# A change to a kernel

A Trainium2 kernel in Tile for eight cores. Each change is traced through the code before it is run; then its result is given, and at the end why.

## The inputs

From the reference program:

~~~python
D_MODEL = 1024
BATCH = 1
SEQ = 512
DEPTH = 2
N_A = DEPTH // 2
N_B = DEPTH - N_A
CONV_WIDTH = 3
N_HEADS = 8
HEAD_DIM = 64
V_DIM = 2 * HEAD_DIM
D_FF = 4 * D_MODEL
Q_BLOCK = 128
EPS = 1e-6
NEG_INF = -1e30
kernel_name = "yoco_shortconv_diffattn_trunk"
_drawn_inputs = setup_float32
def setup_float32(seed: int = 0) -> dict:
    key = jax.random.key(0)
    ks = jax.random.split(key, 24)
    f32 = jnp.float32
    def nrm(k, shape, scale):
        return jax.random.normal(k, shape, f32) * scale
    def gain(k, shape):
        return 1.0 + 0.02 * jax.random.normal(k, shape, f32)
    D = D_MODEL
    return {
        "x": jax.random.normal(ks[0], (BATCH, SEQ, D), f32),
        "a_norm": gain(ks[1], (N_A, D)),
        "a_w_in": nrm(ks[2], (N_A, D, 3 * D), D ** -0.5),
        "a_conv": nrm(ks[3], (N_A, CONV_WIDTH, D), CONV_WIDTH ** -0.5),
        "a_w_out": nrm(ks[4], (N_A, D, D), D ** -0.5),
        "kv_norm": gain(ks[5], (D,)),
        "w_kv": nrm(ks[6], (D, N_HEADS * 2 * HEAD_DIM + N_HEADS * V_DIM), D ** -0.5),
        "k_norm": gain(ks[7], (HEAD_DIM,)),
        "b_norm": gain(ks[8], (N_B, D)),
        "w_q": nrm(ks[9], (N_B, D, N_HEADS * 2 * HEAD_DIM), D ** -0.5),
        "q_norm": gain(ks[10], (N_B, HEAD_DIM)),
        "lam_q1": nrm(ks[11], (N_B, HEAD_DIM), 0.1),
        "lam_k1": nrm(ks[12], (N_B, HEAD_DIM), 0.1),
        "lam_q2": nrm(ks[13], (N_B, HEAD_DIM), 0.1),
        "lam_k2": nrm(ks[14], (N_B, HEAD_DIM), 0.1),
        "sub_norm": gain(ks[15], (N_B, V_DIM)),
        "w_o": nrm(ks[16], (N_B, N_HEADS * V_DIM, D), (N_HEADS * V_DIM) ** -0.5),
        "mlp_norm": gain(ks[17], (DEPTH, D)),
        "w_up": nrm(ks[18], (DEPTH, D, D_FF), D ** -0.5),
        "w_down": nrm(ks[19], (DEPTH, D_FF, D), D_FF ** -0.5),
    }
def setup_float32(seed=0):
    import zlib
    import numpy as np
    out = dict(_drawn_inputs(seed))
    spreads = {}
    factors = {'kv_norm': 6.849,
     'k_norm': 8.0,
     'b_norm': 8.0,
     'q_norm': 8.0,
     'lam_k1': 3.357,
     'lam_q2': 3.85,
     'lam_k2': 5.641,
     'sub_norm': 8.0,
     'mlp_norm': 2.83}
    for name, (base, spread) in spreads.items():
        noise = np.random.default_rng([zlib.crc32(name.encode()), seed]).standard_normal(out[name].shape)
        drawn = base * np.exp(spread * noise) if base else spread * noise
        out[name] = __import__('jax').numpy.asarray(drawn.astype(out[name].dtype))
    for name, factor in factors.items():
        out[name] = (out[name] * factor).astype(out[name].dtype)
    return out
def setup_inputs():
    return {k: jnp.asarray(v).astype(jnp.bfloat16) for k, v in setup_float32(0).items()}
~~~

## The kernel

This version passes the check below.

~~~python
import math
from concourse import mybir
import concourse.bass as bass
ALU = mybir.AluOpType
AF = mybir.ActivationFunctionType
AX = mybir.AxisListType
BF = mybir.dt.bfloat16
F32 = mybir.dt.float32
FP = mybir.dt.float16
CORES = ("core_a", "core_b", "hbm")
GROUPS = [list(range(8))]
EPS = 1e-6
LAM_INIT = 0.8 - 0.6 * math.exp(-0.3 * 1)
NEG = -1e30
Q = 4
T = 128
D = 1024
RSC = 2.0 ** -4
BIAS = 4.0
WINDOW = 0.12
BANKS = 8
def input_shard_spec():
    return {
        "a_w_out": (None, None, CORES),
        "w_q": (None, None, CORES),
        "w_o": (None, None, CORES),
        "w_up": (None, None, CORES),
        "w_down": (None, CORES, None),
    }
class Step:
    __slots__ = ("eng", "dur", "r", "w", "banks", "fn", "q", "lat", "lp", "start", "end", "pre", "idx")
class Plan:
    def __init__(self):
        self.steps = []
    def add(self, eng, dur, r, w, fn, q=0, banks=(), lat=0.1, pre=0.0):
        s = Step()
        s.eng, s.dur, s.r, s.w, s.banks, s.fn, s.q, s.lat, s.pre = eng, dur, list(r), list(w), list(banks), fn, q, lat, pre
        s.start = s.end = None
        s.idx = len(self.steps)
        self.steps.append(s)
    def order(self):
        steps = self.steps
        writer = {}
        for s in steps:
            for k in s.w:
                assert k not in writer, k
                writer[k] = s
        deps = [[writer[k] for k in s.r] for s in steps]
        users = [[] for _ in steps]
        for s in steps:
            for d in deps[s.idx]:
                users[d.idx].append(s)
        touch = {}
        for s in steps:
            for b in s.banks:
                touch.setdefault(b, []).append(s)
        def path(s):
            if s.lp is None:
                s.lp = s.pre + s.dur + s.lat + max([path(u) for u in users[s.idx]], default=0.0)
            return s.lp
        for s in steps:
            s.lp = None
        for s in reversed(steps):
            path(s)
        prio = [s.lp + BIAS * (Q - 1 - s.q) for s in steps]
        free = {}
        bank_free = [0.0] * BANKS
        bank_of = {}
        left = [len(d) for d in deps]
        ready = [s for s in steps if left[s.idx] == 0]
        est = [0.0] * len(steps)
        done = []
        INF = 1e9
        while ready:
            cand = []
            for s in ready:
                t = max(est[s.idx], free.get(s.eng, 0.0))
                new = [b for b in s.banks if b not in bank_of]
                if new:
                    t = max(t, min(bank_free))
                if t < INF:
                    cand.append((t, -prio[s.idx], s))
            assert cand, "no bank"
            t0, _, s0 = min(cand, key=lambda c: (c[0], c[1]))
            t, _, s = min((c for c in cand if c[2].eng == s0.eng and c[0] <= t0 + WINDOW), key=lambda c: (c[1], c[0]))
            ready.remove(s)
            for b in s.banks:
                if b not in bank_of:
                    i = min(range(BANKS), key=lambda j: (bank_free[j] > t, -bank_free[j] if bank_free[j] <= t else 0))
                    bank_of[b] = i
                    bank_free[i] = INF
            s.start, s.end = t, t + s.dur
            free[s.eng] = s.end
            done.append(s)
            for b in s.banks:
                if all(x.start is not None for x in touch[b]):
                    bank_free[bank_of[b]] = max(x.end + x.lat for x in touch[b])
            for u in users[s.idx]:
                est[u.idx] = max(est[u.idx], s.end + s.lat + u.pre)
                left[u.idx] -= 1
                if left[u.idx] == 0:
                    ready.append(u)
        assert len(done) == len(steps)
        self.span = max(s.end for s in steps)
        return sorted(steps, key=lambda s: (s.start, s.idx))
def kernel(tc, ins, outs):
    nc = tc.nc
    pid = nc.partition_id()
    V, S, PE, G, SP = nc.vector, nc.scalar, nc.tensor, nc.gpsimd, nc.sync
    own = bass.ds(pid * 128, 128)
    P = Plan()
    with tc.sbuf_pool(name="const", bufs=1) as cp, \
         tc.sbuf_pool(name="wts", bufs=1) as wp, \
         tc.sbuf_pool(name="act", bufs=1) as ap, \
         tc.psum_pool(name="ps", bufs=BANKS) as pp:
        def bank(dt=F32):
            return pp.tile([128, 512 if dt == F32 else 1024], dt, name="bank", tag="bank")
        def per_q(nm, shape, dt, tag=None):
            return [ap.tile(shape, dt, name=f"{nm}{q}", **({"tag": f"{tag}{q}"} if tag else {})) for q in range(Q)]
        def kp(src):
            return src.rearrange("(k p) f -> p k f", p=128)
        xr = per_q("xr", [128, D], BF, tag="xr")
        win = wp.tile([128, 8, 3, 128], BF, name="win", tag="win")
        wo_a = wp.tile([128, 8, 128], BF, name="wo_a")
        wo_b = wp.tile([128, 8, 128], BF, name="wo_b")
        wup = [wp.tile([128, 8, 512], BF, name=f"wup{l}") for l in range(2)]
        wdn = [wp.tile([128, 4, D], BF, name=f"wdn{l}") for l in range(2)]
        wqkvf = wp.tile([128, 8, 384], FP, name="wqkvf")
        rowsN = cp.tile([8, 128], BF, name="rowsN")
        rowsA = cp.tile([8, 128], BF, name="rowsA")
        rowsB = cp.tile([32, 128], BF, name="rowsB")
        lamr = cp.tile([1, 4, 64], BF, name="lamr")
        SYNC = mybir.DependencyInfo(mybir.DependencyClass.Sync, mybir.DependencyReason.DATA)
        gates = {}
        def dma(out, in_, gate=None, eng=None):
            i = (eng or SP).dma_start(out=out, in_=in_)
            if gate is not None:
                tc.add_manual_dep(i.ins, gates[gate].ins.name, SYNC, reason="load order")
        ident = cp.tile([128, 128], FP, name="ident")
        identb = cp.tile([128, 128], BF, name="identb")
        identf = cp.tile([128, 128], F32, name="identf")
        maskn = cp.tile([128, 128], BF, name="maskn")
        onesb = cp.tile([128, 1], BF, name="onesb")
        onesr = cp.tile([1, 128], F32, name="onesr")
        zeros = cp.tile([128, 512], BF, name="zeros")
        epst = cp.tile([128, 1], F32, name="epst")
        gainN = cp.tile([128, 8], F32, name="gainN")
        gainA = cp.tile([128, 8], F32, name="gainA")
        gainB = cp.tile([128, 32], F32, name="gainB")
        qg = cp.tile([128, 2], F32, name="qg")
        subg = cp.tile([128, 1], F32, name="subg")
        neglam = cp.tile([128, 1], F32, name="neglam")
        lp = cp.tile([1, 2, 64], F32, name="lp")
        l2 = cp.tile([1, 2], F32, name="l2")
        l3 = cp.tile([1, 1], F32, name="l3")
        G_A = {"mlp0": gainA[:, 0:1], "mlp1": gainA[:, 1:2], "c0": gainA[:, 2:3], "c1": gainA[:, 3:4], "c2": gainA[:, 4:5]}
        u = ap.tile([128, 2 + Q * T], F32, name="u")
        kT = ap.tile([128, Q * T], FP, name="kT")
        vt = ap.tile([128, Q, 128], FP, name="vt")
        junk = [ap.tile([128, D], BF, name=f"junk{i}") for i in range(2)]
        xn = per_q("xn", [128, D], FP, tag="xn")
        xnT = per_q("xnT", [128, 8, T], FP, tag="xnT")
        ms0, lnx, r0, ir0, eph = (per_q(n, [128, 1], F32) for n in ("ms0_", "lnx", "r0_", "ir0_", "eph"))
        R0 = per_q("R0_", [128, T], F32)
        x0T = per_q("x0T", [128, T], FP)
        xg = [per_q(f"xg{i}_", [128, T], F32) for i in range(2)]
        vs, y, bs = per_q("vs", [128, T], F32, tag="vs"), per_q("y", [128, T], F32, tag="y"), per_q("bs", [128, T], F32)
        gmine, gall = per_q("gmine", [128, T], FP), per_q("gall", [128, 8, T], FP)
        XDT = (FP, FP, BF)
        xm = [per_q(f"xm{i}_", [128, T], XDT[i]) for i in range(3)]
        xa = [per_q(f"xa{i}_", [128, 8, T], XDT[i]) for i in range(3)]
        sq_ = [per_q(f"sq{i}_", [128, T], BF) for i in range(3)]
        sm_ = [per_q(f"ssm{i}_", [128, 1], F32) for i in range(3)]
        sa = [per_q(f"ssa{i}_", [128, 8, 1], F32) for i in range(3)]
        msx = [per_q(f"msx{i}_", [128, 1], F32) for i in range(3)]
        res = [per_q("res0_", [128, T], F32), xm[1], per_q("res2_", [128, T], F32)]
        PDT = (FP, BF)
        pa = [per_q(f"pa{i}_", [128, 8, T], PDT[i]) for i in range(2)]
        omine, oall = per_q("omine", [128, T], FP), per_q("oall", [128, 8, T], FP)
        xo = per_q("xo", [128, T], FP)
        fm, fa = per_q("fm", [128, 128], BF), per_q("fa", [128, 8, 128], BF)
        shared = [t for grp in (gall, oall, fa, *xa, *sa, *pa) for t in grp]
        late = {}
        def new(key, shape, dt, tag=None):
            nm = "_".join(str(k) for k in key)
            late[key] = ap.tile(shape, dt, name=nm, **({"tag": tag} if tag else {}))
            return late[key]
        NX = 11 * Q
        with tc.collective(replica_groups=GROUPS, shared_outs=[t[:] for t in shared], sems=NX) as cc:
            sems = list(cc.sems)
            def exchange(dst, src, pat="R p f -> S p R f", a2a=False):
                s = sems.pop()
                n = cc.remote_dma_broadcast_einops(dst[:], src[:], remote_sem=s,
                                                   **({"rearrange": pat} if a2a else {"repeat": pat}))
                cc.wait_inc(s, n, acquire=[dst[:]])
            def pe(dur, r, w, fn, q, banks):
                P.add("PE", dur, r, w, fn, q, banks, lat=0.12)
            def act(dur, r, w, fn, q, banks=()):
                P.add("ACT", dur, r, w, fn, q, banks, lat=0.15)
            def dve(dur, r, w, fn, q, banks=()):
                P.add("DVE", dur, r, w, fn, q, banks, lat=0.1)
            def xch(r, w, fn, q, small=False):
                P.add("X", 0.03 if small else 0.75, r, w, fn, q, lat=0.3, pre=0.5)
            def ld(dur, r, w, fn, q=0):
                P.add("X", dur, r, w, fn, q, lat=1.1, pre=1.15)
            B = {}
            E = mybir.EngineType
            region = tc.manual_schedule(engines={E.PE, E.Activation, E.DVE, E.Pool})
            region.__enter__()
            V.memset(rowsA[:], 0.0)
            V.memset(rowsB[:], 0.0)
            V.memset(epst[:], EPS)
            S.dma_start(out=rowsN[:], in_=ins["a_norm"][0].rearrange("(k p) -> k p", p=128))
            for b in range(3):
                SP.dma_start(out=xr[b][:], in_=ins["x"][0, b * 128:(b + 1) * 128, :])
            for j in (1, 2, 0):
                SP.dma_start(out=win[:, :, j, :], in_=kp(ins["a_w_in"][0][:, bass.ds(pid * 128 + j * 1024, 128)]))
                if j == 1:
                    SP.dma_start(out=rowsA[0:2, :], in_=ins["mlp_norm"][:, own])
                    SP.dma_start(out=rowsA[2:5, :], in_=ins["a_conv"][0][:, own])
            SP.dma_start(out=xr[3][:], in_=ins["x"][0, 384:512, :])
            SP.dma_start(out=wo_a[:], in_=kp(ins["a_w_out"][0]))
            S.preload_act_table_set("natural_log_exp_and_others")
            V.memset(identf[:], 1.0)
            G.affine_select(out=identf[:], in_=identf[:], pattern=[[-1, 128]], compare_op=ALU.is_equal, fill=0.0,
                            base=0, channel_multiplier=1)
            V.memset(zeros[:], 0.0)
            V.memset(maskn[:], 0.0)
            V.memset(onesb[:], 1.0)
            V.memset(onesr[:], 1.0)
            V.memset(u[:, 0:2], 0.0)
            V.memset(qg[:], 0.0)
            V.tensor_copy(out=identb[:], in_=identf[:])
            V.tensor_copy(out=ident[:], in_=identf[:])
            G.affine_select(out=maskn[:], in_=maskn[:], pattern=[[-1, 128]], compare_op=ALU.is_ge, fill=NEG,
                            base=0, channel_multiplier=1)
            wb = bank()
            for _ in range(9):
                PE.matmul(wb[:], lhsT=zeros[:, 0:128], rhs=zeros[:], start=True, stop=True)
            for key, t in (("x0", 2.8), ("x1", 3.6), ("x2", 4.5), ("x3", 9.9), ("wc", 6.2), ("wv", 7.7), ("wb", 9.15),
                           ("rowsN", 3.0), ("rowsA", 6.5), ("woa", 11.4)):
                P.add("at_" + key, 0.0, [], [key], None, 0, lat=t)
            P.add("PE", 5.0, [], ["warm"], None, 0, lat=0.0)
            def rows_T(key, out, rows, n):
                def f():
                    B[key] = bank(BF)
                    PE.transpose(B[key][:, 0:n], rows[:], identb[0:n, 0:n])
                pe(0.07, [key, "warm"], [key + "t"], f, 0, [key])
                act(0.06, [key + "t"], [key + "g"], lambda: S.copy(out[:], B[key][:, 0:n]), 0, [key])
            rows_T("rowsN", gainN, rowsN, 8)
            rows_T("rowsA", gainA, rowsA, 8)
            def load(key, out, in_, dur, gate=None):
                ld(dur, [gate] if gate else ["woa_q"], [key], lambda: dma(out, in_, gate))
            P.add("at_woa_q", 0.0, [], ["woa_q"], None, 0, lat=9.1)
            UG = {0: [None, None, None, ("g", 0)], 1: [("pm", 0, 0, 1), ("pm", 0, 0, 1), ("pm", 0, 1, 1), ("pm", 0, 1, 1)]}
            DG = {0: [("g", 1), ("g", 1), ("g", 2), ("xm", 0, 0)], 1: [("xm", 1, 0), ("xm", 1, 1), ("xm", 1, 1), ("pm", 0, 3, 1)]}
            def load_up(l):
                s = kp(ins["w_up"][l])
                for c in range(4):
                    load(("up", l, c), wup[l][:, 2 * c:2 * c + 2, :], s[:, 2 * c:2 * c + 2, :], 0.78, UG[l][c])
            def load_dn(l):
                s = kp(ins["w_down"][l])
                for c in range(4):
                    load(("dn", l, c), wdn[l][:, c, :], s[:, c, :], 0.78, DG[l][c])
            load_up(0)
            load_dn(0)
            wq = {}
            def load_qkv():
                src = (ins["w_q"][0], ins["w_kv"][:, own], ins["w_kv"][:, bass.ds(pid * 128 + 1024, 128)])
                gs = (("xm", 0, 1), ("xm", 0, 2), ("xm", 0, 3))
                for c in range(2):
                    for j in range(3):
                        def f(c=c, j=j, g=gs[j]):
                            if not wq:
                                wq["t"] = wp.tile([128, 8, 384], BF, name="wqkv", tag="win")
                            dma(wq["t"][:, 4 * c:4 * c + 4, j * 128:(j + 1) * 128], kp(src[j])[:, 4 * c:4 * c + 4, :], g)
                        ld(0.75, [gs[j]], [("wq", c, j)], f, 0)
            load_qkv()
            load_up(1)
            load("wob", wo_b[:], kp(ins["w_o"][0]), 1.46, ("pm", 0, 2, 1))
            load_dn(1)
            def rows_late():
                SP.dma_start(out=rowsB[0:8, :], in_=ins["kv_norm"][:].rearrange("(k p) -> k p", p=128))
                SP.dma_start(out=rowsB[8:16, :], in_=ins["b_norm"][0].rearrange("(k p) -> k p", p=128))
                SP.dma_start(out=rowsB[16:17, :], in_=ins["sub_norm"][:, :])
                for c in range(2):
                    SP.dma_start(out=rowsB[17:18, c * 64:(c + 1) * 64], in_=ins["q_norm"][:, :])
                    SP.dma_start(out=rowsB[18:19, c * 64:(c + 1) * 64],
                                 in_=ins["k_norm"][:].rearrange("(o d) -> o d", o=1))
                for n, nm in enumerate(("lam_q1", "lam_k1", "lam_q2", "lam_k2")):
                    SP.dma_start(out=lamr[:, n, :], in_=ins[nm][:, :])
            P.add("X", 0.1, [("g", 1)], ["rowsB"], rows_late, 0, lat=6.0, pre=1.0)
            rows_T("rowsB", gainB, rowsB, 32)
            def small_consts():
                for c in range(2):
                    sl = slice(c * 64, (c + 1) * 64)
                    V.tensor_scalar(out=qg[sl, c:c + 1], in0=gainB[sl, 17:18], scalar1=gainB[sl, 18:19], scalar2=0.125,
                                    op0=ALU.mult, op1=ALU.mult)
                V.tensor_scalar(out=subg[:], in0=gainB[:, 16:17], scalar1=1.0 - LAM_INIT, scalar2=None, op0=ALU.mult)
                V.tensor_tensor(out=lp[:, 0, :], in0=lamr[:, 0, :], in1=lamr[:, 1, :], op=ALU.mult)
                V.tensor_tensor(out=lp[:, 1, :], in0=lamr[:, 2, :], in1=lamr[:, 3, :], op=ALU.mult)
                V.tensor_reduce(out=l2[:], in_=lp[:], axis=AX.X, op=ALU.add)
            def lam_mm():
                B["lam"] = bank()
                PE.matmul(B["lam"][:, 0:1], lhsT=onesr[:], rhs=l3[:], start=True, stop=True)
            dve(1.0, ["rowsBg"], ["qg", "l2"], small_consts, 1)
            act(0.1, ["l2"], ["l2e"], lambda: S.activation(l2[:], l2[:], AF.Exp), 1)
            dve(0.13, ["l2e"], ["l3"], lambda: V.tensor_scalar(
                out=l3[:], in0=l2[:, 1:2], scalar1=l2[:, 0:1], scalar2=-LAM_INIT, op0=ALU.subtract, op1=ALU.add), 1)
            pe(0.3, ["l3"], ["lamp"], lam_mm, 1, ["lam"])
            dve(0.1, ["lamp"], ["lam"], lambda: V.tensor_copy(out=neglam[:], in_=B["lam"][:, 0:1]), 1, ["lam"])
            for k in range(8):
                act(0.2, ["rowsBg", ("wq", k // 4, 0)], [("fq", k)], lambda k=k: S.activation(
                    wqkvf[:, k, 0:128], wq["t"][:, k, 0:128], AF.Copy, scale=gainB[:, 8 + k:9 + k]), 0)
                dve(0.2, ["rowsBg", ("wq", k // 4, 1), ("wq", k // 4, 2)], [("fk", k)], lambda k=k: V.tensor_scalar(
                    out=wqkvf[:, k, 128:384], in0=wq["t"][:, k, 128:384], scalar1=gainB[:, k:k + 1], scalar2=None,
                    op0=ALU.mult), 0)
            def front(q):
                xb = xr[q]
                def sq_act():
                    S.activation(junk[0][:], xb[:], AF.Square, scale=1.0 / 32, accum_out=ms0[q][:])
                def sq_dve():
                    V.scalar_tensor_tensor(out=junk[1][:], in0=xb[:], scalar=1.0 / D, in1=xb[:], op0=ALU.mult,
                                           op1=ALU.mult, accum_out=ms0[q][:])
                (dve if q == 1 else act)(1.1 if q == 1 else 1.04, [f"x{q}"], [("ms0", q)], sq_dve if q == 1 else sq_act, q)
                act(0.19, [("ms0", q)], [("lnx", q)], lambda: S.activation(lnx[q][:], ms0[q][:], AF.Ln, bias=epst[:]), q)
                act(0.1, [("lnx", q)], [("r0", q)], lambda: S.activation(r0[q][:], lnx[q][:], AF.Exp, scale=-0.5), q)
                dve(0.4, [("r0", q)], [("xn", q)], lambda: V.tensor_scalar(
                    out=xn[q][:], in0=xb[:], scalar1=r0[q][:], scalar2=None, op0=ALU.mult), q)
                def tr(j):
                    t = B["xt", q, j] = bank(FP)
                    for k in range(4):
                        kk = 4 * j + k
                        PE.transpose(t[:, k * T:(k + 1) * T], xn[q][:, kk * 128:(kk + 1) * 128], ident[:])
                def ev0():
                    V.tensor_tensor(out=xnT[q][:, 0:4, :], in0=B["xt", q, 0][:, 0:512].rearrange("p (k t) -> p k t", k=4),
                                    in1=gainN[:, 0:4].unsqueeze(2).to_broadcast([128, 4, T]), op=ALU.mult)
                def ev1():
                    for k in range(4):
                        S.activation(xnT[q][:, 4 + k, :], B["xt", q, 1][:, k * T:(k + 1) * T], AF.Copy,
                                     scale=gainN[:, 4 + k:5 + k])
                for j in range(2):
                    pe(0.27, [("xn", q), "warm"], [("xt", q, j)], lambda j=j: tr(j), q, [("xt", q, j)])
                dve(0.6, [("xt", q, 0), "rowsNg"], [("xnT", q, 0)], ev0, q, [("xt", q, 0)])
                act(1.0, [("xt", q, 1), "rowsNg"], [("xnT", q, 1)], ev1, q, [("xt", q, 1)])
                def r0_mm():
                    B["r0", q] = bank()
                    PE.matmul(B["r0", q][:, 0:T], lhsT=r0[q][:].to_broadcast([128, 128]), rhs=identf[:], start=True,
                              stop=True)
                pe(0.26, [("r0", q), "warm"], [("r0p", q)], r0_mm, q, [("r0", q)])
                act(0.16, [("r0p", q)], [("R0", q)], lambda: S.copy(R0[q][:], B["r0", q][:, 0:T]), q, [("r0", q)])
                def own_tr():
                    B["own", q] = bank(FP)
                    PE.transpose(B["own", q][:, 0:T], xn[q][:, own], ident[:])
                pe(0.07, [("xn", q)], [("own", q)], own_tr, q, [("own", q)])
                act(0.16, [("own", q)], [("x0T", q)], lambda: S.copy(x0T[q][:], B["own", q][:, 0:T]), q, [("own", q)])
                act(0.25, [("x0T", q), "rowsAg"], [("xg", 0, q)], lambda: S.activation(
                    xg[0][q][:], x0T[q][:], AF.Copy, scale=G_A["mlp0"]), q)
                act(0.1, [("lnx", q)], [("ir0", q)], lambda: S.activation(ir0[q][:], lnx[q][:], AF.Exp, scale=0.5), q)
                act(0.1, [("lnx", q)], [("eph0", q)], lambda: S.activation(eph[q][:], lnx[q][:], AF.Exp, scale=-1.0), q)
                dve(0.07, [("eph0", q)], [("eph", q)], lambda: V.tensor_scalar(
                    out=eph[q][:], in0=eph[q][:], scalar1=EPS, scalar2=None, op0=ALU.mult), q)
                def in_mm(j, slot):
                    if slot != 1:
                        B["in", q, slot // 2] = bank()
                    o = B["in", q, slot // 2][:, (slot % 2) * T:(slot % 2 + 1) * T]
                    for k in range(8):
                        PE.matmul(o, lhsT=win[:, k, j, :], rhs=xnT[q][:, k, :], start=k == 0, stop=k == 7)
                xs = [("xnT", q, 0), ("xnT", q, 1)]
                pe(0.54, xs + ["wc"], [("c", q)], lambda: in_mm(1, 0), q, [("in", q, 0)])
                pe(0.54, xs + ["wv", ("c", q)], [("v", q)], lambda: in_mm(2, 1), q, [("in", q, 0)])
                pe(0.54, xs + ["wb"], [("b", q)], lambda: in_mm(0, 2), q, [("in", q, 1)])
                cv = lambda: B["in", q, 0]
                o = 2 + q * T
                act(0.16, [("v", q)], [("vs", q)], lambda: S.copy(vs[q][:], cv()[:, T:2 * T]), q, [("in", q, 0)])
                dve(0.2, [("vs", q)], [("u", q)], lambda: V.tensor_tensor(
                    out=u[:, o:o + T], in0=cv()[:, 0:T], in1=vs[q][:], op=ALU.mult), q, [("in", q, 0)])
                prev = [("u", q - 1)] if q else []
                dve(0.2, [("u", q), "rowsAg"], [("y0", q)], lambda: V.tensor_scalar(
                    out=y[q][:], in0=u[:, o:o + T], scalar1=G_A["c2"], scalar2=None, op0=ALU.mult), q)
                dve(0.3, [("y0", q)] + prev, [("y1", q)], lambda: V.scalar_tensor_tensor(
                    out=y[q][:], in0=u[:, o - 1:o - 1 + T], scalar=G_A["c1"], in1=y[q][:], op0=ALU.mult, op1=ALU.add), q)
                dve(0.3, [("y1", q)], [("y2", q)], lambda: V.scalar_tensor_tensor(
                    out=y[q][:], in0=u[:, o - 2:o - 2 + T], scalar=G_A["c0"], in1=y[q][:], op0=ALU.mult, op1=ALU.add), q)
                dve(0.2, [("b", q), ("R0", q)], [("bs", q)], lambda: V.tensor_tensor(
                    out=bs[q][:], in0=B["in", q, 1][:, 0:T], in1=R0[q][:], op=ALU.mult), q, [("in", q, 1)])
                def g():
                    gates["g", q] = V.tensor_tensor(out=gmine[q][:], in0=bs[q][:], in1=y[q][:], op=ALU.mult)
                dve(0.2, [("bs", q), ("y2", q)], [("g", q)], g, q)
                xch([("g", q)], [("G", q)], lambda: exchange(gall[q], gmine[q]), q)
            def stats(i, q, dep):
                act(0.2, [dep], [("sq", i, q)], lambda: S.activation(sq_[i][q][:], res[i][q][:], AF.Square), q)
                def mm():
                    B["st", i, q] = bank()
                    PE.matmul(B["st", i, q][:, 0:1], lhsT=sq_[i][q][:], rhs=onesb[:], start=True, stop=True)
                pe(0.05, [("sq", i, q)], [("stp", i, q)], mm, q, [("st", i, q)])
                dve(0.07, [("stp", i, q)], [("sm", i, q)], lambda: V.tensor_copy(
                    out=sm_[i][q][:], in_=B["st", i, q][:, 0:1]), q, [("st", i, q)])
                xch([("sm", i, q)], [("S", i, q)], lambda: exchange(sa[i][q], sm_[i][q]), q, small=True)
            def mean_square(i, q):
                ms = msx[i][q]
                V.tensor_reduce(out=ms[:], in_=sa[i][q][:].rearrange("p r b -> p b r"), axis=AX.X, op=ALU.add)
                V.scalar_tensor_tensor(out=ms[:], in0=ms[:], scalar=1.0 / D, in1=eph[q][:], op0=ALU.mult, op1=ALU.add)
            def out_proj(i, q, w, wkey, src, skey, res_in, rkeys, rg, g):
                def mm():
                    B["op", i, q] = bank()
                    for k in range(8):
                        PE.matmul(B["op", i, q][:, 0:T], lhsT=w[:, k, :], rhs=src[q][:, k, :], start=k == 0, stop=k == 7)
                pe(0.54, [skey, wkey], [("opp", i, q)], mm, q, [("op", i, q)])
                def pay():
                    gates["xm", i, q] = V.scalar_tensor_tensor(
                        out=xm[i][q][:], in0=B["op", i, q][:, 0:T], scalar=g, in1=rg[q][:], op0=ALU.mult, op1=ALU.add)
                dve(0.28, [("opp", i, q)] + rkeys, [("xm", i, q)], pay, q, [("op", i, q)])
                xch([("xm", i, q)], [("X", i, q)], lambda: exchange(xa[i][q], xm[i][q]), q)
                dve(0.2, [("opp", i, q)] + rkeys, [("res", i, q)], lambda: V.tensor_tensor(
                    out=res[i][q][:], in0=B["op", i, q][:, 0:T], in1=res_in[:], op=ALU.add), q, [("op", i, q)])
                stats(i, q, ("res", i, q))
            def mlp(l, i, q):
                def up(j):
                    z = B["up", l, q, j] = bank()
                    for mm in range(2):
                        m = 2 * j + mm
                        for k in range(8):
                            PE.matmul(z[:, mm * T:(mm + 1) * T], lhsT=wup[l][:, k, m * 128:(m + 1) * 128],
                                      rhs=xa[i][q][:, k, :], start=k == 0, stop=k == 7)
                def relu(j):
                    if ("r", l, q) not in late:
                        new(("r", l, q), [128, 512], FP, tag=f"r{q}")
                    S.activation(late["r", l, q][:, 256 * j:256 * j + 256], B["up", l, q, j][:, 0:256], AF.Relu, scale=RSC)
                def square(j):
                    if ("a", l, q) not in late:
                        new(("a", l, q), [128, 512], PDT[l], tag=f"a{q}")
                    r = late["r", l, q][:, 256 * j:256 * j + 256]
                    V.tensor_tensor(out=late["a", l, q][:, 256 * j:256 * j + 256], in0=r, in1=r, op=ALU.mult)
                for j in range(2):
                    pe(1.06, [("X", i, q)] + [("up", l, c) for c in range(4)], [("up_", l, q, j)], lambda j=j: up(j), q,
                       [("up", l, q, j)])
                    act(0.27, [("up_", l, q, j)], [("r", l, q, j)], lambda j=j: relu(j), q, [("up", l, q, j)])
                    dve(0.2, [("r", l, q, j)], [("a", l, q, j)], lambda j=j: square(j), q)
                def down(j):
                    z = B["dn", l, q, j] = bank()
                    a = late["a", l, q]
                    for mm in range(4):
                        m = 4 * j + mm
                        for k in range(4):
                            PE.matmul(z[:, mm * T:(mm + 1) * T], lhsT=wdn[l][:, k, m * 128:(m + 1) * 128],
                                      rhs=a[:, k * T:(k + 1) * T], start=k == 0, stop=k == 3)
                def evac(j):
                    if ("pm", l, q) not in late:
                        new(("pm", l, q), [128, 8, T], PDT[l], tag=f"xnT{q}")
                    o = late["pm", l, q][:, 4 * j:4 * j + 4, :].rearrange("p m t -> p (m t)")
                    if j:
                        gates["pm", l, q, j] = S.copy(o, B["dn", l, q, j][:])
                    else:
                        gates["pm", l, q, j] = V.tensor_copy(out=o, in_=B["dn", l, q, j][:])
                for j in range(2):
                    pe(1.06, [("a", l, q, 0), ("a", l, q, 1)] + [("dn", l, c) for c in range(4)], [("dn_", l, q, j)],
                       lambda j=j: down(j), q, [("dn", l, q, j)])
                    (act if j else dve)(0.48 if j else 0.6, [("dn_", l, q, j)], [("pm", l, q, j)], lambda j=j: evac(j), q,
                                        [("dn", l, q, j)])
                xch([("pm", l, q, 0), ("pm", l, q, 1)], [("PA", l, q)],
                    lambda: exchange(pa[l][q], late["pm", l, q], "R p S f -> S p R f", a2a=True), q)
                def ms():
                    mean_square(i, q)
                    V.reciprocal(out=msx[i][q][:], in_=msx[i][q][:])
                def ms_mm():
                    B["ms", l, q] = bank()
                    PE.matmul(B["ms", l, q][:, 0:T], lhsT=msx[i][q][:].to_broadcast([128, 128]), rhs=identf[:], start=True,
                              stop=True)
                def r2():
                    t = new(("r2", l, q), [128, T], F32, tag=f"vs{q}")
                    V.scalar_tensor_tensor(out=t[:], in0=B["ms", l, q][:, 0:T], scalar=RSC ** -2, in1=R0[q][:],
                                           op0=ALU.mult, op1=ALU.mult)
                dve(0.6, [("S", i, q), ("eph", q)], [("ms", l, q)], ms, q)
                pe(0.27, [("ms", l, q)], [("msp", l, q)], ms_mm, q, [("ms", l, q)])
                dve(0.28, [("msp", l, q), ("R0", q)], [("r2", l, q)], r2, q, [("ms", l, q)])
                def sum_mm():
                    B["sum", l, q] = bank()
                    for r in range(8):
                        PE.matmul(B["sum", l, q][:, 0:T], lhsT=(ident if l == 0 else identb)[:], rhs=pa[l][q][:, r, :],
                                  start=r == 0, stop=r == 7)
                def scaled():
                    t = new(("t2", l, q), [128, T], F32, tag=f"y{q}")
                    V.tensor_tensor(out=t[:], in0=B["sum", l, q][:, 0:T], in1=late["r2", l, q][:], op=ALU.mult)
                pe(0.54, [("PA", l, q)], [("sum", l, q)], sum_mm, q, [("sum", l, q)])
                dve(0.2, [("sum", l, q), ("r2", l, q)], [("t2", l, q)], scaled, q, [("sum", l, q)])
            def mlp0_out(q):
                def add():
                    gates["xm", 1, q] = V.tensor_tensor(out=xm[1][q][:], in0=late["t2", 0, q][:], in1=res[0][q][:],
                                                        op=ALU.add)
                dve(0.2, [("t2", 0, q), ("res", 0, q)], [("xm", 1, q)], add, q)
                xch([("xm", 1, q)], [("X", 1, q)], lambda: exchange(xa[1][q], xm[1][q]), q)
                act(0.25, [("xm", 1, q), "rowsAg"], [("xg", 1, q)], lambda: S.activation(
                    xg[1][q][:], xm[1][q][:], AF.Copy, scale=G_A["mlp1"]), q)
                stats(1, q, ("xm", 1, q))
            def attention(q):
                n = (q + 1) * 128
                rx, ep, s4 = (ap.tile([128, c], F32, name=f"{nm}{q}") for nm, c in (("rx", 1), ("ep", 1), ("s4", 4)))
                sqk = ap.tile([128, 256], F32, name=f"sqk{q}")
                qr = ap.tile([128, 128], FP, name=f"qr{q}")
                kn = ap.tile([128, 2, 64], FP, name=f"kn{q}")
                qT = ap.tile([128, 2, 128], FP, name=f"qT{q}")
                mx, sx = (ap.tile([128, 2], F32, name=f"{nm}{q}") for nm in ("mx", "sx"))
                nl, e0, so = (ap.tile([128, 1], F32, name=f"{nm}{q}") for nm in ("nl", "e0_", "so"))
                on = ap.tile([128, 128], FP, name=f"on{q}")
                def scales():
                    mean_square(1, q)
                    V.tensor_scalar(out=ep[:], in0=msx[1][q][:], scalar1=EPS, scalar2=None, op0=ALU.mult)
                dve(0.55, [("S", 1, q), ("eph", q)], [("ep", q)], scales, q)
                act(0.1, [("ep", q)], [("rx0", q)], lambda: S.activation(rx[:], msx[1][q][:], AF.Ln), q)
                act(0.1, [("rx0", q)], [("rx", q)], lambda: S.activation(rx[:], rx[:], AF.Exp, scale=-0.5), q)
                def qkv():
                    B["z", q] = bank()
                    for k in range(8):
                        PE.matmul(B["z", q][:, 0:384], lhsT=xa[1][q][:, k, :], rhs=wqkvf[:, k, :], start=k == 0,
                                  stop=k == 7)
                pe(1.35, [("X", 1, q)] + [(f, k) for k in range(8) for f in ("fq", "fk")], [("z", q)], qkv, q, [("z", q)])
                z = lambda: B["z", q]
                act(0.27, [("z", q)], [("sqk", q)], lambda: S.activation(sqk[:], z()[:, 0:256], AF.Square, scale=0.125),
                    q, [("z", q)])
                dve(0.34, [("sqk", q)], [("s4a", q)], lambda: V.tensor_reduce(
                    out=s4[:], in_=sqk[:].rearrange("p (g d) -> p g d", g=4), axis=AX.X, op=ALU.add), q)
                act(0.16, [("z", q)], [("qr", q)], lambda: S.copy(qr[:], z()[:, 0:128]), q, [("z", q)])
                act(0.19, [("s4a", q), ("ep", q)], [("s4b", q)], lambda: S.activation(s4[:], s4[:], AF.Ln, bias=ep[:]), q)
                act(0.1, [("s4b", q)], [("s4", q)], lambda: S.activation(s4[:], s4[:], AF.Exp, scale=-0.5), q)
                dve(0.2, [("s4", q), ("z", q)], [("kn", q)], lambda: V.tensor_tensor(
                    out=kn[:], in0=z()[:, 128:256].rearrange("p (g d) -> p g d", g=2),
                    in1=s4[:, 2:4].unsqueeze(2).to_broadcast([128, 2, 64]), op=ALU.mult), q, [("z", q)])
                act(0.25, [("z", q), ("rx", q)], [("vt", q)], lambda: S.activation(
                    vt[:, q, :], z()[:, 256:384], AF.Copy, scale=rx[:]), q, [("z", q)])
                def tq():
                    B["tq", q] = bank(FP)
                    PE.transpose(B["tq", q][:, 0:128], qr[:], ident[:])
                def tk():
                    B["tk", q] = bank(FP)
                    PE.transpose(B["tk", q][:, 0:128], kn[:].rearrange("p g d -> p (g d)"), ident[:])
                pe(0.07, [("qr", q)], [("tq", q)], tq, q, [("tq", q)])
                for c in range(2):
                    dve(0.19, [("tq", q), "qg"], [("qT", q, c)], lambda c=c: V.tensor_scalar(
                        out=qT[:, c, :], in0=B["tq", q][:, 0:128], scalar1=qg[:, c:c + 1], scalar2=None, op0=ALU.mult),
                        q, [("tq", q)])
                pe(0.07, [("kn", q)], [("tk", q)], tk, q, [("tk", q)])
                dve(0.13, [("tk", q)], [("kT", q)], lambda: V.tensor_copy(
                    out=kT[:, q * 128:n], in_=B["tk", q][:, 0:128]), q, [("tk", q)])
                def score(c):
                    zz = B["sc", q, c] = bank()
                    PE.matmul(zz[:, 0:n], lhsT=qT[:, c, :], rhs=kT[:, 0:n], start=True, stop=False)
                    PE.matmul(zz[:, q * 128:n], lhsT=identb[:], rhs=maskn[:], start=False, stop=True)
                def expo(c):
                    if ("p", q) not in late:
                        new(("p", q), [128, 2, 512], FP, tag=f"xn{q}")
                    S.activation(late["p", q][:, c, 0:n], B["sc", q, c][:, 0:n], AF.Exp, bias=mx[:, c:c + 1],
                                 scale=s4[:, c:c + 1], accum_out=sx[:, c:c + 1])
                ks = [("kT", j) for j in range(q + 1)]
                for c in range(2):
                    pe(0.066 * (q + 2), [("qT", q, c)] + ks, [("sc", q, c)], lambda c=c: score(c), q, [("sc", q, c)])
                    dve(0.07 + 0.134 * (q + 1), [("sc", q, c)], [("mx", q, c)], lambda c=c: V.tensor_reduce(
                        out=mx[:, c:c + 1], in_=B["sc", q, c][:, 0:n], axis=AX.X, op=ALU.max, negate=True), q,
                        [("sc", q, c)])
                    dve(0.07, [("mx", q, c), ("s4", q)], [("mb", q, c)], lambda c=c: V.tensor_tensor(
                        out=mx[:, c:c + 1], in0=mx[:, c:c + 1], in1=s4[:, c:c + 1], op=ALU.mult), q)
                    act(0.33 + 0.107 * (q + 1), [("mb", q, c)], [("p", q, c)], lambda c=c: expo(c), q, [("sc", q, c)])
                dve(0.08, [("p", q, 1)], [("nl0", q)], lambda: V.reciprocal(out=nl[:], in_=sx[:, 1:2]), q)
                dve(0.19, [("nl0", q), ("p", q, 0), "lam"], [("nl", q)], lambda: V.tensor_scalar(
                    out=nl[:], in0=nl[:], scalar1=sx[:, 0:1], scalar2=neglam[:], op0=ALU.mult, op1=ALU.mult), q)
                def mix():
                    t = new(("aa", q), [128, 2, 512], FP, tag=f"xr{q}")
                    p = late["p", q]
                    V.scalar_tensor_tensor(out=t[:, 0, 0:n], in0=p[:, 1, 0:n], scalar=nl[:], in1=p[:, 0, 0:n],
                                           op0=ALU.mult, op1=ALU.add)
                dve(0.13 + 0.134 * (q + 1), [("nl", q)], [("aa", q)], mix, q)
                dve(0.13, [("p", q, 0)], [("e0", q)], lambda: V.tensor_scalar(
                    out=e0[:], in0=sx[:, 0:1], scalar1=sx[:, 0:1], scalar2=EPS, op0=ALU.mult, op1=ALU.mult), q)
                def at():
                    B["at", q] = bank(FP)
                    for j in range(q + 1):
                        PE.transpose(B["at", q][:, j * 128:(j + 1) * 128], late["aa", q][:, 0, j * 128:(j + 1) * 128],
                                     ident[:])
                def at_ev():
                    (S.copy if q % 2 else V.tensor_copy)(late["aa", q][:, 1, 0:n], B["at", q][:, 0:n])
                pe(0.07 * (q + 1), [("aa", q)], [("at", q)], at, q, [("at", q)])
                if q % 2:
                    act(0.05 + 0.107 * (q + 1), [("at", q)], [("aT", q)], at_ev, q, [("at", q)])
                else:
                    dve(0.065 + 0.067 * (q + 1), [("at", q)], [("aT", q)], at_ev, q, [("at", q)])
                def pv():
                    B["o", q] = bank()
                    for j in range(q + 1):
                        PE.matmul(B["o", q][:, 0:128], lhsT=late["aa", q][:, 1, j * 128:(j + 1) * 128], rhs=vt[:, j, :],
                                  start=j == 0, stop=j == q)
                pe(0.07 * (q + 1), [("aT", q)] + [("vt", j) for j in range(q + 1)], [("o", q)], pv, q, [("o", q)])
                act(0.25, [("o", q)], [("so0", q)], lambda: S.activation(
                    junk[0][:, 0:128], B["o", q][:, 0:128], AF.Square, scale=128 ** -0.5, accum_out=so[:]), q, [("o", q)])
                act(0.19, [("so0", q), ("e0", q)], [("so1", q)], lambda: S.activation(so[:], so[:], AF.Ln, bias=e0[:]), q)
                act(0.1, [("so1", q)], [("so", q)], lambda: S.activation(so[:], so[:], AF.Exp, scale=-0.5), q)
                dve(0.32, [("so", q), ("r0", q)], [("on", q)], lambda: V.tensor_scalar(
                    out=on[:], in0=B["o", q][:, 0:128], scalar1=so[:], scalar2=r0[q][:], op0=ALU.mult, op1=ALU.mult), q,
                    [("o", q)])
                def ot():
                    B["ot", q] = bank(FP)
                    PE.transpose(B["ot", q][:, 0:128], on[:], ident[:])
                pe(0.07, [("on", q)], [("ot", q)], ot, q, [("ot", q)])
                act(0.25, [("ot", q), "qg"], [("om", q)], lambda: S.activation(
                    omine[q][:], B["ot", q][:, 0:128], AF.Copy, scale=subg[:]), q, [("ot", q)])
                xch([("om", q)], [("O", q)], lambda: exchange(oall[q], omine[q]), q)
            def finish(q):
                dve(0.2, [("t2", 1, q), ("res", 2, q)], [("xo", q)], lambda: V.tensor_tensor(
                    out=xo[q][:], in0=late["t2", 1, q][:], in1=res[2][q][:], op=ALU.add), q)
                def tr():
                    B["ft", q] = bank(FP)
                    PE.transpose(B["ft", q][:, 0:T], xo[q][:], ident[:])
                pe(0.07, [("xo", q)], [("ft", q)], tr, q, [("ft", q)])
                act(0.25, [("ft", q), ("ir0", q)], [("fm", q)], lambda: S.activation(
                    fm[q][:], B["ft", q][:, 0:T], AF.Copy, scale=ir0[q][:]), q, [("ft", q)])
                xch([("fm", q)], [("F", q)], lambda: exchange(fa[q], fm[q]), q)
                P.add("SP", 0.1, [("F", q)], [("out", q)], lambda: SP.dma_start(
                    out=outs[0][0, q * T:(q + 1) * T, :], in_=fa[q][:].rearrange("p r f -> p (r f)")), q, lat=3.5)
            for q in range(Q):
                front(q)
                out_proj(0, q, wo_a, "woa", gall, ("G", q), x0T[q], [("xg", 0, q)], xg[0], G_A["mlp0"])
                mlp(0, 0, q)
                mlp0_out(q)
                attention(q)
                out_proj(2, q, wo_b, "wob", oall, ("O", q), res[1][q], [("xg", 1, q)], xg[1], G_A["mlp1"])
                mlp(1, 2, q)
                finish(q)
            for s in P.order():
                if s.fn is not None:
                    s.fn()
            region.__exit__(None, None, None)
~~~

## The check

Each version is built for the chip and then run in the instruction-level simulator with its race detector on. The run must end, and the outputs must be finite and agree with the reference within bounds. A version can fail by a data race, a semaphore race, a deadlock, NaN or inf, wrong values, a read of memory that it has not written, or a refusal by the build. The simulator fills memory that was never written with NaN and refuses most reads of bytes that still belong to an earlier tile. Tile gives a tile its slot at its first write; tiles of one tag take their slots in the order in which the code first writes them, while other ready work may be reordered; a deadlock over slots is found when the kernel is built.

## Change 1, to the kernel above

~~~diff
--- before.py
+++ after.py
@@ -205,7 +205,7 @@
                 P.add("X", dur, r, w, fn, q, lat=1.1, pre=1.15)
             B = {}
             E = mybir.EngineType
-            region = tc.manual_schedule(engines={E.PE, E.Activation, E.DVE, E.Pool})
+            region = tc.manual_schedule(engines={E.PE, E.Activation, E.DVE, E.Pool, E.SP})
             region.__enter__()
             V.memset(rowsA[:], 0.0)
             V.memset(rowsB[:], 0.0)
~~~

### Trace

1. The diff has one hunk. The set given to `tc.manual_schedule` gains `E.SP`. No buffer, bank, tag, shape, index or semaphore count changes. What is altered is the order of instructions on the SP queue: the opening loads, `dma(...)` from `load`, `load_qkv` and `rows_late`, the four output stores in `finish`, and whatever part of `exchange` the builder puts on SP.

2. Meaning of the region: the four engines already listed run in the order that `for s in P.order(): ... s.fn()` writes. The body of `manual_schedule` is left out, as is the engine that carries `remote_dma_broadcast_einops` and `wait_inc`. The hazard to test is an SP instruction that waits at the head of its queue for something that can only follow a later SP instruction.

3. Legality: is a DMA allowed on an engine in the set? `S.dma_start(out=rowsN[:], ...)` is issued on Activation, already in the set, inside the region. `pid = nc.partition_id()` is computed before `region.__enter__()`, so the register behind `own` exists before the first SP use. No operand changes.

4. Opening SP order: x0, x1, x2, win j=1, two `rowsA` loads, win j=2, win j=0, x3, `wo_a`. The `rowsA` loads wait on `V.memset(rowsA[:], 0.0)`, the first traced Vector instruction, which waits on nothing. All the others write fresh tiles. This prefix drains.

5. Gated loads: does a gate exist, and earlier in the order? `load` puts `[gate]` into the step's reads, and `order` appends a step only after its writers. For `up` c=3 the gate is `("g", 0)`; `g()` sets `gates["g", q]` before that load is traced. A middle load, `dn` 0 c=3, has `("xm", 0, 0)`, set by `pay`. The last, `dn` 1 c=3, has `("pm", 0, 3, 1)`, set by `evac(1)` for q=3. Each wait points backward in the trace.

6. Could such a wait hold back an exchange that its own gate needs? `("xm", 0, 0)` needs G(0), whose step precedes it in the plan and therefore precedes the gated load. If exchanges sit on SP, their sends and waits are ahead of the load too. All eight cores run one plan, so exchange k is at the same point on each; by induction each core reaches send k. This also covers a blocking `wait_inc` on SP.

7. Slot waits are not in the plan's dependencies. The one SP write into a reused slot is `wp.tile([128, 8, 384], BF, name="wqkv", tag="win")`, bufs=1. Its gate is `("xm", 0, 1)` at the earliest, which does not depend on `in_mm` for q=3. Could the first wqkv DMA precede the last read of `win` and block SP while PE needs a later load?

8. Times by hand: x3 is at 9.9; square, Ln, Exp, scaling, transposes and evacuation bring xnT(3) to about 13, so the last `in_mm` starts near 14 to 15, with some PE contention. On X, up c0 takes 10.25 to 11.03, then G(0) until 11.8, then further loads and exchanges of 0.75 to 0.78 each. g(1) comes near 11 and its exchange cannot start before 11.5. The remaining `up` loads and the `dn` loads, q=0 with long paths, tend to rank above G(1), which loses BIAS 4. Even with G(1) at once, xm(0,1) ends after 13.5, and `pre=1.15` puts wqkv at 14.7 or later; with the loads ahead it is nearer 20.

9. Those times are rough, so the other case is followed: if wqkv were traced slightly before the last `in_mm(3)`, that matmul reads only `win`, loaded by the drained prefix, and `xnT[3]`, computed from x3. A cycle would further need a pinned instruction, such as a PE instruction ahead of it, that waits on wqkv or on an SP step placed after wqkv. With wqkv near 20 that interval is empty. The suspicion closes on the estimate, not on an exact run.

10. The other reused SBUF tags (`xr`, `xn`, `xnT`, `vs`, `y`, `r`, `a`) are rewritten by Vector or Scalar after data ancestors that end the old tile's use. `aa` on `xr{q}` follows the front's readers. No SP write is there.

11. Does fixed order weaken synchronisation? The Trainium skill says that DMAs on one queue are not ordered in completion and that a dependent must wait on the semaphore. Tile's read and write dependencies remain; only issue order is pinned. The stores wait for `("F", q)` data through `acquire=[dst[:]]`. `rows_late` has no gate operand; its loads into `rowsB` wait on the opening `V.memset(rowsB[:], 0.0)`, and `lamr` is fresh.

12. Nothing found produces a race, unwritten data or changed arithmetic. The riskiest access is the wqkv load into `win`'s slot at the head of an in-order SP queue; its gate `("xm", 0, 1)` after G(1) puts it behind the last `in_mm`. The residual risk is a slot or collective deadlock from an unseen builder rule. The forecast is a pass.

Verdict before the run: it passes the check (chance of passing: 85 in 100).

### Result

The version deadlocked.

~~~text
concourse.bass_interp.DeadlockException: Deadlock detected!
Tile wqkv_707 (needed by I-708, InstDMACopy from kernel.py::136) is waiting for a slot of tag 'win' of pool 'wts' (bufs=1); all of that tag's slots are held by win_117.
If the tiles on a line above must be live at the same time, raise bufs= for their tag or give some of them another tag.
Core 0, ins I-746, InstDMACopy from kernel.py::136 deadlocked waiting for instruction I-708, InstDMACopy from kernel.py::136 to start in instruction I-746
Core 0, ins I-774, InstDMACopy from kernel.py::136 deadlocked waiting for instruction I-746, InstDMACopy from kernel.py::136 to start in instruction I-774
Core 0, ins I-802, InstMatmult from kernel.py::446 deadlocked waiting for instruction I-774, InstDMACopy from kernel.py::136 to complete in instruction I-802
Core 0, ins I-803, InstMatmult from kernel.py::446 deadlocked waiting for instruction I-802, InstMatmult from kernel.py::446 to start in instruction I-803
Core 0, ins I-804, InstMatmult from kernel.py::446 deadlocked waiting for instruction I-803, InstMatmult from kernel.py::446 to start in instruction I-804
Core 0, ins I-806, InstMatmult from kernel.py::446 deadlocked waiting for instruction I-774, InstDMACopy from kernel.py::136 to complete in instruction I-806
Core 0, ins I-806, InstMatmult from kernel.py::446 deadlocked waiting for instruction I-803, InstMatmult from kernels/tile
~~~

## Trying a fix

`I-708` is the first `wqkv` load and waits for `win_117`'s slot. The change pins SP, so `I-746` and `I-774` cannot start before it. Line 446, counted from the hunk header, is the matmul in `down`; `I-802` waits for `I-774`, which is therefore a `wdn` load. The `in_mm` readers that still hold `win` likely stand behind it on PE; the message is cut there. Steps 7 to 9 suspected this wait but assumed the `dn` loads came first. `order` sees only `gs[j]`, not the release of `win`. A repair can have that release planned first or no shared slot. A separate tag leaves the plan untouched, while extra reads would reshuffle it. Counted space is about 196 KiB per partition, plus 6 for the tag, under 208.

~~~diff
--- before.py
+++ after.py
@@ -273,5 +273,5 @@
                         def f(c=c, j=j, g=gs[j]):
                             if not wq:
-                                wq["t"] = wp.tile([128, 8, 384], BF, name="wqkv", tag="win")
+                                wq["t"] = wp.tile([128, 8, 384], BF, name="wqkv", tag="wqkv")
                             dma(wq["t"][:, 4 * c:4 * c + 4, j * 128:(j + 1) * 128], kp(src[j])[:, 4 * c:4 * c + 4, :], g)
                         ld(0.75, [gs[j]], [("wq", c, j)], f, 0)
~~~

With its own tag, `wqkv` waits only for its gate, which stands earlier in the trace. The other reused tags are rewritten after ancestors that include their last readers, and the plan releases banks before reuse. SP then has no forward wait left. New risks are the extra 6144 bytes per partition, with roughly 6 KiB counted as spare, and a collective fault that the first deadlock hid. Both look small. Chance of passing: 88 in 100.

The patched version passed the check.

The run confirms that the patched version passes; it was not run on a chip. It cures the fault: the wait on `win` is gone and `E.SP` stays in the set. It gives up slot sharing, 6144 bytes per partition. The space total was estimated, and the build only shows that the tiles fit. "waits only for its gate" is too narrow: the load also keeps its turn on SP. The printed lines show no other SP load into a reused slot.

## Why change 1 failed

The deciding rule comes from the message and the code: in an in-order queue, a DMA that waits for a slot holds every load behind it, while the plan orders keys and banks but not slots. Before the change SP was outside the set, so a dn load could go ahead of `wqkv`. The readers still open belong to `front(3)`, since `DG[0]` puts every `in_mm` of q=0 to 2 before `down`. The patch changes only the slot, so its pass confirms that the wait for that slot was part of the cycle; those readers likely stood behind `down` on PE, and by the message `down` waited for a `wdn` load behind `wqkv` on SP.

On a chip. The build stops while the instructions are being ordered, so no program exists and nothing reaches a chip.

The trace in hindsight. Steps 7 to 9 reached the right slot and stated the right condition, then dismissed it. Step 9 says "With wqkv near 20 that interval is empty" on the strength of step 8's guess that the dn loads rank ahead. Step 8's own bounds, 14.7 for wqkv against 14 to 15 for the last `in_mm`, already overlapped. Both placements in step 8 were wrong for the emitted order: a `wdn` load came after `wqkv`, and the last `in_mm` came after the `down` that waits for that load. The trace never ran the plan's PE order: `prio` adds 4.0 per earlier q, so `up` and `down` of early quarters compete with `in_mm` of q=3. Nor did it place each dn load, though `DG[0]` gates chunk 2 on `("g", 2)`.

`down` lists every `("dn", l, c)` of its layer among its reads, which is the PE instruction step 9 asked for. The plan is printed and deterministic, so the order could be computed.

Step 12 is false in saying that the gate puts wqkv "behind the last `in_mm`": no dependency in the plan does. Step 6's blocking case does not arise, since `wait_inc` here executes nothing.

To carry over. When a queue is added to a fixed-order set, check at least each reused slot first written on it: with bufs=1, every use of the old tile must be able to finish without any instruction placed at or after that write on that queue. Prove this from dependencies or the exact emitted order, because a cost plan without slot edges does not guarantee it.
